# A change to a kernel

A Trainium2 kernel in Tile for eight cores. Each change is traced through the code before it is run; then its result is given, and at the end why.

## The inputs

From the reference program:

~~~python
D_MODEL = 1024
BATCH = 1
SEQ = 2048
DEPTH = 1
DEC_BATCH = 1
DEC_SEQ = 512
PAST_LEN = 128
N_MIXERS = 4
D_FF = 4 * D_MODEL
EPS = 1e-6
POOL_WINDOWS = (2, 4, 8, 16)
N_POOL_GROUPS = len(POOL_WINDOWS)
POOL_GROUP = D_MODEL // N_POOL_GROUPS
CONV_WIDTH = 31
SGU_WIDTH = D_MODEL
SGU_HEADS = 4
SGU_HEAD_DIM = SGU_WIDTH // SGU_HEADS
SGU_CHUNK = 128
FNET_GROUPS = 4
FNET_GROUP = D_MODEL // FNET_GROUPS
N_POOL_LAYERS = (DEPTH - 0 + N_MIXERS - 1) // N_MIXERS
N_CONV_LAYERS = (DEPTH - 1 + N_MIXERS - 1) // N_MIXERS
N_SGU_LAYERS = (DEPTH - 2 + N_MIXERS - 1) // N_MIXERS
N_FNET_LAYERS = (DEPTH - 3 + N_MIXERS - 1) // N_MIXERS
kernel_name = "interleaved_pool_conv_sgu_fourier_encoder"
_drawn_inputs = setup_float32
def setup_float32(seed: int = 0) -> dict:
    key = jax.random.key(0)
    ks = jax.random.split(key, 32)
    D = D_MODEL
    def nrm(k, shape, scale):
        return jax.random.normal(k, shape, jnp.float32) * scale
    def gain(k, shape):
        return 1.0 + 0.05 * jax.random.normal(k, shape, jnp.float32)
    return {
        "x_prompt": nrm(ks[0], (BATCH, SEQ, D), 1.0),
        "x_sample": nrm(ks[1], (DEC_BATCH, DEC_SEQ, D), 1.0),
        "norm_mix_g": gain(ks[2], (DEPTH, D)),
        "norm_mlp_g": gain(ks[3], (DEPTH, D)),
        "w_up": nrm(ks[4], (DEPTH, D, D_FF), D ** -0.5),
        "w_down": nrm(ks[5], (DEPTH, D_FF, D), D_FF ** -0.5),
        "final_norm_g": gain(ks[6], (D,)),
        "pool_w": nrm(ks[7], (N_POOL_LAYERS, N_POOL_GROUPS, POOL_GROUP, POOL_GROUP), POOL_GROUP ** -0.5),
        "pool_scale": gain(ks[8], (N_POOL_LAYERS, D)),
        "conv_w_in": nrm(ks[9], (N_CONV_LAYERS, D, 2 * D), D ** -0.5),
        "conv_b_in": nrm(ks[10], (N_CONV_LAYERS, 2 * D), 0.02),
        "conv_dw": nrm(ks[11], (N_CONV_LAYERS, CONV_WIDTH, D), CONV_WIDTH ** -0.5),
        "conv_dw_b": nrm(ks[12], (N_CONV_LAYERS, D), 0.02),
        "conv_ln_g": gain(ks[13], (N_CONV_LAYERS, D)),
        "conv_ln_b": nrm(ks[14], (N_CONV_LAYERS, D), 0.02),
        "conv_w_out": nrm(ks[15], (N_CONV_LAYERS, D, D), D ** -0.5),
        "conv_b_out": nrm(ks[16], (N_CONV_LAYERS, D), 0.02),
        "sgu_w_in": nrm(ks[17], (N_SGU_LAYERS, D, 2 * SGU_WIDTH), D ** -0.5),
        "sgu_b_in": nrm(ks[18], (N_SGU_LAYERS, 2 * SGU_WIDTH), 0.02),
        "sgu_ln_g": gain(ks[19], (N_SGU_LAYERS, SGU_WIDTH)),
        "sgu_ln_b": nrm(ks[20], (N_SGU_LAYERS, SGU_WIDTH), 0.02),
        "sgu_ws": nrm(ks[21], (N_SGU_LAYERS, SGU_HEADS, SGU_CHUNK, SGU_CHUNK), SGU_CHUNK ** -0.5),
        "sgu_bs": gain(ks[22], (N_SGU_LAYERS, SGU_HEADS, SGU_CHUNK)),
        "sgu_w_out": nrm(ks[23], (N_SGU_LAYERS, SGU_WIDTH, D), SGU_WIDTH ** -0.5),
        "sgu_b_out": nrm(ks[24], (N_SGU_LAYERS, D), 0.02),
        "fnet_w_out": nrm(ks[25], (N_FNET_LAYERS, D, D), D ** -0.5),
        "fnet_b_out": nrm(ks[26], (N_FNET_LAYERS, D), 0.02),
    }
def setup_float32(seed=0):
    import zlib
    import numpy as np
    out = dict(_drawn_inputs(seed))
    spreads = {}
    factors = {}
    for name, (base, spread) in spreads.items():
        noise = np.random.default_rng([zlib.crc32(name.encode()), seed]).standard_normal(out[name].shape)
        drawn = base * np.exp(spread * noise) if base else spread * noise
        out[name] = __import__('jax').numpy.asarray(drawn.astype(out[name].dtype))
    for name, factor in factors.items():
        out[name] = (out[name] * factor).astype(out[name].dtype)
    return out
def setup_inputs():
    return {k: jnp.asarray(v).astype(jnp.bfloat16) for k, v in setup_float32(0).items()}
~~~

## The kernel

This version passes the check below.

~~~python
from contextlib import ExitStack
import ml_dtypes
import numpy as np
import concourse.bass as bass
from concourse import mybir
from concourse.libnrt import PhysicalAddress, get_dma_mask_from_physical, physical_to_logical_core_id
D = 1024
F = 4096
S_P = 2048
S_S = 512
NP_ = 256
NS_ = 64
NT = NP_ + NS_
WINS = (2, 4, 8, 16)
EPS = 1e-6
KT = D // 128
FT = F // 128
DS = D // 2 + 1
ROWS = (128, 128, 112)
REACH = (((0, 136, 0),), ((120, 256, 0),), ((0, 8, 0), (248, 320, 8)))
WID = (136, 136, 80)
BOFF = (0, 4 * WID[0], 4 * (WID[0] + WID[1]))
NBAND = 4 * sum(WID)
TOEP = 144
NSTAT = 4 * TOEP + 128
NEND = 4 * WID[2] + NS_
def input_shard_spec():
    return {}
def _rank0_of(arm):
    first = arm.logical - arm.logical % 8
    for k in range(128):
        if physical_to_logical_core_id(k, arm.node_id_4) == first:
            return PhysicalAddress.from_phys(k, node_id=arm.node_id_4)
    raise AssertionError(first)
def _inside(g, t, lo, hi, win):
    a, b = np.maximum(t - win // 2, lo), np.minimum(t + win // 2, hi)
    return (g >= a) & (g < b), b - a
def _table():
    r, t = np.arange(128)[:, None], np.arange(TOEP)[None] - 8
    stat = [_inside(r, t, -999, 999, win)[0] / win - (r == t) for win in WINS] + [np.eye(128)]
    ends = np.zeros((8, ROWS[2], NEND), np.float32)
    for pid in range(8):
        own = 256 * pid
        rows_s = min(max(64 * pid - 8, 0), S_S - 80) + np.arange(80)[:, None]
        rows_p = np.concatenate([max(own - 8, 0) + np.arange(16), min(own + 248, S_P - 16) + np.arange(16)])[:, None]
        cols_s = 64 * pid + np.arange(64)[None]
        cols_p = own + np.concatenate([np.arange(8), 248 + np.arange(8)])[None]
        mine = (rows_p >= own) & (rows_p < own + 256)
        for w, win in enumerate(WINS):
            o = w * WID[2]
            full, cnt = _inside(rows_s, cols_s, 0, S_S, win)
            ends[pid, :80, o + 16:o + 80] = full / cnt - (rows_s == cols_s)
            full, cnt = _inside(rows_p, cols_p, 0, S_P, win)
            ends[pid, 80:, o:o + 16] = full / cnt - mine * _inside(rows_p, cols_p, -9999, 9999, win)[0] / win
        ends[pid, :80, 4 * WID[2]:] = rows_s == cols_s
    return np.concatenate(stat, 1).astype(ml_dtypes.bfloat16), ends.astype(ml_dtypes.bfloat16)
def kernel(tc, ins, outs):
    nc = tc.nc
    bf, f32 = mybir.dt.bfloat16, mybir.dt.float32
    AF, OP = mybir.ActivationFunctionType, mybir.AluOpType
    ENG = mybir.EngineType
    ts = bass.ts
    stat_np, ends_np = _table()
    stat_t = nc.inline_tensor(stat_np, name="band_table")
    ends_t = nc.inline_tensor(ends_np, name="ends_table")
    x_p, x_s = ins["x_prompt"][0], ins["x_sample"][0]
    w_up = ins["w_up"][0].rearrange("(k p) f -> p k f", p=128)
    w_dn = ins["w_down"][0].rearrange("(k p) d -> p k d", p=128)
    pool_w = ins["pool_w"][0].rearrange("g (c p) e -> p (g c) e", p=128)
    out_p, out_s = outs[0][0], outs[1][0]
    with ExitStack() as st:
        E = st.enter_context
        c = E(tc.sbuf_pool(name="c", bufs=1))
        wup_pool = E(tc.sbuf_pool(name="wup", bufs=5))
        wk = E(tc.sbuf_pool(name="wk", bufs=3))
        ps = E(tc.psum_pool(name="ps", bufs=8))
        pro = tc.sbuf_pool(name="pro", bufs=1)
        pr = pro.__enter__()
        def bank():
            return ps.tile([128, 512], f32, name="mm")
        pw = pr.tile([128, 8, 256], bf, name="pw")
        gv = pr.tile([24, 128], bf, name="gv")
        scb = pr.tile([128, D], bf, name="scb")
        xt = [pr.tile([128, D], bf, name=f"xt{r}") for r in range(3)]
        stat = c.tile([128, NSTAT], bf, name="stat")
        ends = pr.tile([ROWS[2], NEND], bf, name="ends")
        for i, n in enumerate(("norm_mix_g", "norm_mlp_g")):
            nc.gpsimd.dma_start(out=gv[8 * i:8 * i + 8], in_=ins[n][0].rearrange("(k p) -> k p", p=128))
        nc.gpsimd.dma_start(out=gv[16:24], in_=ins["final_norm_g"].rearrange("(k p) -> k p", p=128))
        for arm in tc.SwitchCoreId([ENG.SP]):
            rank = arm.logical % 8
            own, s0 = 256 * rank, min(max(64 * rank - 8, 0), S_S - 80)
            before, after = max(own - 8, 0), min(own + 248, S_P - 16)
            nc.sync.dma_start(out=xt[0][:], in_=x_p[own:own + 128, :])
            nc.sync.dma_start(out=xt[1][:], in_=x_p[own + 128:own + 256, :])
            nc.sync.dma_start(out=xt[2][0:80], in_=x_s[s0:s0 + 80, :])
            nc.sync.dma_start(out=xt[2][80:96], in_=x_p[before:before + 16, :])
            nc.sync.dma_start(out=xt[2][96:112], in_=x_p[after:after + 16, :])
            nc.sync.dma_start(out=stat[:], in_=stat_t[:, :])
            nc.sync.dma_start(out=ends[:], in_=ends_t[rank])
        for a, b in ((0, 512), (512, D)):
            nc.sync.dma_start(out=scb[:, a:b], in_=ins["pool_scale"][0:1, a:b].to_broadcast([128, b - a]))
            nc.sync.dma_start(out=pw[:, a // 128:b // 128], in_=pool_w[:, a // 128:b // 128])
        wub = []
        wdn = c.tile([128, FT, D], bf, name="wdn")
        def load_up(b):
            t = wup_pool.tile([128, KT, 512], bf, name="wub")
            for h in range(2 if b == 0 else 1):
                ks = slice(4 * h, 4 * h + 4) if b == 0 else slice(0, KT)
                nc.sync.dma_start(out=t[:, ks], in_=w_up[:, ks, ts(b, 512)])
            wub.append(t)
        for b in range(FT // 4):
            load_up(b)
        for h in range(2):
            for b in range(4):
                nc.sync.dma_start(out=wdn[:, ts(b, 8), ts(h, 512)], in_=w_dn[:, ts(b, 8), ts(h, 512)])
        pid = nc.sync.partition_id()
        ident = stat[:, 4 * TOEP:4 * TOEP + 128]
        warm = c.tile([128, 512], bf, name="warm")
        nc.vector.memset(warm[:], 1.0)
        ones = warm[:, 0:128]
        epst = c.tile([128, 1], f32, name="epst")
        nc.vector.memset(epst[:], EPS)
        ssq = pr.tile([128, 6], f32, name="ssq")
        nc.vector.memset(ssq[:], 1.0)
        rest = pr.tile([128, 3], f32, name="rest")
        rms = pr.tile([128, 4], f32, name="rms")
        nc.scalar.activation(out=rms[:, 3:4], in_=epst[:], func=AF.Sqrt)
        gcol = c.tile([128, 24], f32, name="gcol")
        pws = pr.tile([128, 8, 256], bf, name="pws")
        diag = c.tile([128, KT, 128], bf, name="diag")
        junk = pr.tile([128, D], bf, name="junk")
        junk2 = pr.tile([128, D], bf, name="junk2")
        s1 = pr.tile([128, 3], f32, name="s1")
        band = pr.tile([128, NBAND], bf, name="band")
        dT = pr.tile([128, KT, NT], bf, name="dT")
        sq2 = pr.tile([128, KT, NT], bf, name="sq2")
        pad = [c.tile([128, 128], bf, name=f"pad{i}") for i in range(4)]
        x2g = c.tile([128, KT, NT], bf, name="x2g")
        x2r = c.tile([128, KT, NT], bf, name="x2r")
        a2T = c.tile([128, FT, NT], bf, name="a2T")
        s2b = c.tile([128, NT], f32, name="s2b")
        rms2 = c.tile([128, NT], f32, name="rms2")
        def dve_square(r, part, a, b):
            nc.vector.scalar_tensor_tensor(out=junk2[0:ROWS[r], a:b], in0=xt[r][0:ROWS[r], a:b], scalar=1.0,
                                           in1=xt[r][0:ROWS[r], a:b], op0=OP.mult, op1=OP.mult,
                                           accum_out=ssq[0:ROWS[r], part:part + 1])
        def act_square(r, part, a, b):
            nc.scalar.activation(out=junk[0:ROWS[r], a:b], in_=xt[r][0:ROWS[r], a:b], func=AF.Square,
                                 accum_out=ssq[0:ROWS[r], part:part + 1])
        def invert(r):
            nc.vector.reciprocal(s1[0:ROWS[r], r:r + 1], rms[0:ROWS[r], r:r + 1])
        def scale_band(r, eng):
            n = ROWS[r]
            to = band[0:n, BOFF[r]:BOFF[r] + 4 * WID[r]]
            fr = ends[:, 0:4 * WID[2]]
            if r < 2:
                to = to.rearrange("p (w c) -> p w c", w=4)
                fr = stat[:, 0:4 * TOEP].rearrange("p (w c) -> p w c", w=4)[:, :, 8 - 8 * r:8 - 8 * r + WID[r]]
            if eng is nc.scalar:
                eng.activation(out=to, in_=fr, func=AF.Copy, scale=s1[0:n, r:r + 1])
            else:
                eng.tensor_scalar(out=to, in0=fr, scalar1=s1[0:n, r:r + 1], scalar2=None, op0=OP.mult)
        with tc.manual_schedule(engines={ENG.PE, ENG.DVE, ENG.Activation, ENG.Pool}):
            wp = bank()
            def spin(n):
                for i in range(n):
                    nc.tensor.matmul(wp[:], lhsT=ones, rhs=warm[:], start=True, stop=True)
            spin(10)
            def scale_pool(eng, a, n):
                eng.tensor_tensor(
                    out=pws[:, a:a + n].rearrange("p (g c) e -> p g c e", c=2),
                    in0=pw[:, a:a + n].rearrange("p (g c) e -> p g c e", c=2),
                    in1=scb[:, 128 * a:128 * (a + n)].rearrange("p (g c e) -> p g c e", g=n // 2, c=1).to_broadcast([128, n // 2, 2, 256]),
                    op=OP.mult)
            px, pd = {}, {}
            def place(e):
                px[e] = bank()
                for r, (a, b) in enumerate(((0, 128), (128, 256), (256, 320))):
                    rhs = ident if r < 2 else ends[0:80, 4 * WID[2]:]
                    n = ROWS[r] if r < 2 else 80
                    nc.tensor.matmul(px[e][:, a:b], lhsT=xt[r][0:n, ts(e, 128)], rhs=rhs,
                                     start=(r == 0), stop=False, skip_group_check=True)
            def root(r):
                n = ROWS[r]
                nc.scalar.activation(out=rms[0:n, r:r + 1], in_=ssq[0:n, 2 * r:2 * r + 1], func=AF.Sqrt, scale=1.0 / D, bias=rest[0:n, r:r + 1])
            def share(r):
                n = ROWS[r]
                nc.vector.tensor_scalar(out=rest[0:n, r:r + 1], in0=ssq[0:n, 2 * r + 1:2 * r + 2], scalar1=1.0 / D, scalar2=EPS, op0=OP.mult, op1=OP.add)
            for r, part in enumerate((512, 512, 640)):
                act_square(r, 2 * r, 0, part)
                dve_square(r, 2 * r + 1, part, D)
                if r == 1:
                    share(0)
                    root(0)
            share(1)
            share(2)
            gps = bank()
            nc.tensor.matmul(gps[:, 0:24], lhsT=gv[:], rhs=ident[0:24, 0:24], start=True, stop=True)
            root(1)
            root(2)
            nc.scalar.activation(out=gcol[:], in_=gps[:, 0:24], func=AF.Copy)
            invert(0)
            scale_band(0, nc.vector)
            invert(1)
            invert(2)
            scale_band(1, nc.vector)
            scale_band(2, nc.vector)
            scale_pool(nc.vector, 0, 2)
            for g in range(1, 4):
                scale_pool(nc.gpsimd, 2 * g, 2)
            def pooled(k, r):
                for i, (a, b, o) in enumerate(REACH[r]):
                    o += BOFF[r] + (k // 2) * WID[r]
                    nc.tensor.matmul(pd[k][:, a:b], lhsT=xt[r][0:ROWS[r], ts(k, 128)], rhs=band[0:ROWS[r], o:o + b - a],
                                     start=(r == 0), stop=(r == 2 and i == 1), skip_group_check=True)
            def drain_pooled(k):
                if k % 2:
                    nc.scalar.activation(out=dT[:, k], in_=pd[k][:, 0:NT], func=AF.Copy, scale=gcol[:, k:k + 1])
                else:
                    nc.vector.tensor_scalar(out=dT[:, k], in0=pd[k][:, 0:NT], scalar1=gcol[:, k:k + 1], scalar2=None, op0=OP.mult)
            def fold(b, a):
                nc.vector.tensor_tensor(out=sq2[:, a], in0=sq2[:, a], in1=sq2[:, b], op=OP.add)
            def mix(e):
                g = e // 2
                for cc in range(2):
                    nc.tensor.matmul(px[e][:, 0:NT], lhsT=pws[:, 2 * g + cc, ts(e % 2, 128)], rhs=dT[:, 2 * g + cc],
                                     start=False, stop=(cc == 1), skip_group_check=True)
                nc.scalar.activation(out=x2r[:, e], in_=px[e][:, 0:NT], func=AF.Copy)
                nc.vector.tensor_scalar(out=x2g[:, e], in0=x2r[:, e], scalar1=gcol[:, 8 + e:9 + e], scalar2=None, op0=OP.mult)
                if e % 2 or e == 6:
                    nc.vector.tensor_tensor(out=sq2[:, e], in0=x2r[:, e], in1=x2r[:, e], op=OP.mult)
                    if e == 3:
                        fold(1, 0)
                else:
                    nc.gpsimd.tensor_tensor(out=sq2[:, e], in0=x2r[:, e], in1=x2r[:, e], op=OP.mult)
            place(0)
            place(1)
            for k in range(6):
                pd[k] = bank()
            for r in range(3):
                for k in range(6):
                    pooled(k, r)
                    if r == 2:
                        drain_pooled(k)
            zz = []
            def up_k(ft, k):
                b = wub[ft // 4]
                nc.tensor.matmul(zz[ft][:, 0:NT], lhsT=b[:, k, ts(ft % 4, 128)], rhs=x2g[:, k], start=(k == 0), stop=(k == KT - 1))
            def more_pooled(k):
                pd[k] = bank()
                for r in range(3):
                    pooled(k, r)
                drain_pooled(k)
            mix(0)
            mix(1)
            more_pooled(6)
            place(2)
            mix(2)
            more_pooled(7)
            place(3)
            mix(3)
            zz.append(bank())
            zz.append(bank())
            for e in range(4, KT):
                place(e)
                for ft in range(2):
                    up_k(ft, e - 4)
                mix(e)
            for k in range(4, KT):
                for ft in range(2):
                    up_k(ft, k)
            for j in range(KT):
                nc.gpsimd.tensor_scalar(out=diag[:, j], in0=ident, scalar1=gcol[:, 16 + j:17 + j], scalar2=None, op0=OP.mult)
            for t in pad:
                nc.gpsimd.memset(t[:], 0.0)
            def up_evac(ft):
                t = wk.tile([128, NT], bf, name="relu")
                nc.vector.scalar_tensor_tensor(out=t[:], in0=zz[ft][:, 0:NT], scalar=0.0, in1=s2b[:], op0=OP.max, op1=OP.mult)
                nc.scalar.activation(out=a2T[:, ft], in_=t[:], func=AF.Square)
            def up(ft):
                zz.append(bank())
                for k in range(KT):
                    up_k(ft, k)
            fold(7, 6)
            fold(5, 4)
            fold(6, 4)
            fold(3, 2)
            fold(2, 0)
            up(2)
            q = bank()
            for i, e in enumerate((0, 4)):
                nc.tensor.matmul(q[:, 0:NT], lhsT=ones, rhs=sq2[:, e], start=(i == 0), stop=(i == 1))
            nc.scalar.activation(out=rms2[:], in_=q[:, 0:NT], func=AF.Sqrt, scale=1.0 / D, bias=epst[:])
            nc.vector.reciprocal(s2b[:], rms2[:])
            for ft in range(3):
                up_evac(ft)
            for ft in range(3, FT):
                up(ft)
                up_evac(ft)
            pro.__exit__(None, None, None)
            rvp = E(tc.sbuf_pool(name="rvp", bufs=1, reuse_waits="tile"))
            near = [rvp.tile([128, 3, D], bf, name=f"near{i}") for i in range(2)]
            far = [rvp.tile([128, 4, D], bf, name=f"far{i}") for i in range(2)]
            near.append(rvp.tile([128, 2, DS], f32, name="near2"))
            far.append(rvp.tile([128, 2, DS], f32, name="far2"))
            os_near = rvp.tile([128, 2, D], bf, name="os_near")
            os_far = rvp.tile([128, 2, D], bf, name="os_far")
            ysend = rvp.tile([64, DS], f32, name="ysend")
            ysend_y = ysend[:].bitcast(bf)
            nc.gpsimd.memset(near[2][:], 0.0)
            nc.gpsimd.memset(far[2][:], 0.0)
            shared = [t[:] for t in near + far]
            cc = E(tc.collective(replica_groups=[list(range(8))], shared_outs=shared, sems=7))
            GROUPS = (((1, 2, 3, 4, 5, 6, 7),), ((1, 2), (3, 4, 5), (6, 7)), ((1, 2), (3, 4, 5), (6, 7)))
            FIRST = (0, 1, 4)
            def slot(ci, r):
                if ci < 2:
                    return near[ci][:, r - 1] if r < 4 else far[ci][:, r - 4]
                if r < 4:
                    return near[2][64:128, 0] if r == 3 else near[2][64 * (r - 1):64 * r, 1]
                return far[2][64 * (r % 2):64 * (r % 2) + 64, (r - 4) // 2]
            def send(ci, src, a, b, first=False, last=False):
                for arm in tc.SwitchCoreId([ENG.Pool]):
                    rank = arm.logical % 8
                    if rank == 0:
                        if first:
                            cc.wait_entry_barrier(synchronizes=shared)
                        if last:
                            for g, ranks in enumerate(GROUPS[ci]):
                                cc.wait_inc(cc.sems[FIRST[ci] + g], (3 if ci == 2 else 1) * sum(16 if r < 4 else 8 for r in ranks),
                                            acquire=[near[0][:], far[0][:]] if ci == 0 else [slot(ci, r) for r in ranks])
                        continue
                    to = _rank0_of(arm)
                    dst = slot(ci, rank)[:, a:b]
                    sem = cc.sems[FIRST[ci] + [g for g, ranks in enumerate(GROUPS[ci]) if rank in ranks][0]]
                    cc.remote_dma(dst, src[:, a:b], remote_sem=sem, pid=to.pnc, routing_id=to.rid,
                                  dma_engine_mask=get_dma_mask_from_physical(arm.pa.phys, to.phys))
            def gather(ci, yo):
                send(ci, yo, 0, D, first=(ci == 0), last=True)
                first = pid == 0
                dst = out_p.rearrange("(r c p) d -> c p r d", c=2, p=128)[ci]
                nc.sync.dma_start(out=dst[:, 0], in_=yo[:], cond=first)
                if ci == 0:
                    nc.sync.dma_start(out=dst[:, 1:4], in_=near[0][:], cond=first)
                    nc.sync.dma_start(out=dst[:, 4:8], in_=far[0][:], cond=first)
                    return
                nc.sync.dma_start(out=dst[:, 1:3], in_=near[1][:, 0:2], cond=first)
                nc.sync.dma_start(out=dst[:, 3], in_=near[1][:, 2], cond=first)
                nc.sync.dma_start(out=dst[:, 4:6], in_=far[1][:, 0:2], cond=first)
                nc.sync.dma_start(out=dst[:, 6:8], in_=far[1][:, 2:4], cond=first)
            def down(j, c0, n, mid):
                m = bank()
                fuse = c0 == 256 and j == KT - 1
                if fuse:
                    nc.tensor.matmul(m[:, 0:n], lhsT=ident, rhs=x2r[:, j, c0:c0 + n], start=True, stop=False)
                for f in range(FT):
                    nc.tensor.matmul(m[:, 0:n], lhsT=wdn[:, f, ts(j, 128)], rhs=a2T[:, f, c0:c0 + n],
                                     start=(f == 0 and not fuse), stop=(f == FT - 1))
                    if f == (16 if n == 128 else 24 if j < 2 else 18) and mid:
                        mid()
                u = wk.tile([128, 128], bf, name="u") if n == 128 else pad[j % 2]
                sq = pad[2] if fuse else wk.tile([128, 128], bf, name="sq")
                if fuse:
                    nc.scalar.activation(out=sq[:, 0:n], in_=m[:, 0:n], func=AF.Square)
                    nc.scalar.activation(out=u[:, 0:n], in_=m[:, 0:n], func=AF.Copy)
                else:
                    nc.vector.tensor_tensor(out=u[:, 0:n], in0=m[:, 0:n], in1=x2r[:, j, c0:c0 + n], op=OP.add)
                    nc.scalar.activation(out=sq[:, 0:n], in_=u[:, 0:n], func=AF.Square)
                return u, sq
            def post(j, n, u, sq, y, ss, acc):
                if j == 0:
                    nc.gpsimd.tensor_copy(acc[0][:, 0:n], sq[:, 0:n])
                elif j < KT - 1:
                    nc.gpsimd.tensor_tensor(out=acc[j == KT - 2][:, 0:n], in0=acc[0][:, 0:n], in1=sq[:, 0:n], op=OP.add)
                else:
                    nc.tensor.matmul(ss[:, 0:1], lhsT=acc[1][:], rhs=ones[:, 0:1], start=True, stop=False)
                    nc.tensor.matmul(ss[:, 0:1], lhsT=sq[:], rhs=ones[:, 0:1], start=False, stop=True)
                nc.tensor.matmul(y[j // 4][:, ts(j % 4, 128)], lhsT=u[:], rhs=diag[:, j], start=True, stop=True)
            def root3(n, ss):
                r3 = wk.tile([128, 1], f32, name="r3")
                nc.scalar.activation(out=r3[0:n], in_=ss[0:n, 0:1], func=AF.Sqrt, scale=1.0 / D, bias=epst[0:n])
                return r3
            def finish(ci, n, y, ss, yo):
                r3 = root3(n, ss)
                s3 = wk.tile([128, 1], f32, name="s3")
                nc.vector.reciprocal(s3[0:n], r3[0:n])
                def rest():
                    nc.scalar.activation(out=yo[:, 0:512], in_=y[0][0:n], func=AF.Copy, scale=s3[0:n])
                    nc.vector.tensor_scalar(out=yo[:, 512:1024], in0=y[1][0:n], scalar1=s3[0:n], scalar2=None, op0=OP.mult)
                    gather(ci, yo)
                later.append(rest)
            def scale_rows(eng, to, fr):
                s3 = fr[:, D // 2:DS]
                fr = fr.bitcast(bf)
                if eng is nc.scalar:
                    eng.activation(out=to, in_=fr[:, 0:D], func=AF.Copy, scale=s3)
                else:
                    eng.tensor_scalar(out=to, in0=fr[:, 0:D], scalar1=s3, scalar2=None, op0=OP.mult)
            def sample_post(j, y, ss):
                if j == 3:
                    nc.scalar.activation(out=ysend_y[:, 0:512], in_=y[0][0:64], func=AF.Copy)
                    send(2, ysend, 0, 256)
                elif j == 5:
                    nc.scalar.activation(out=ysend_y[:, 512:768], in_=y[1][0:64, 0:256], func=AF.Copy)
                elif j == 6:
                    nc.scalar.activation(out=ysend_y[:, 768:896], in_=y[1][0:64, 256:384], func=AF.Copy)
                    send(2, ysend, 256, 448)
                elif j == 7:
                    r3 = root3(64, ss)
                    nc.vector.tensor_copy(ysend_y[:, 896:D], y[1][0:64, 384:512])
                    nc.vector.reciprocal(ysend[:, D // 2:DS], r3[0:64])
                    send(2, ysend, 448, DS, last=True)
                    first = pid == 0
                    dst = out_s.rearrange("(s q) d -> q s d", q=128)
                    scale_rows(nc.vector, os_near[0:64, 0], ysend[:])
                    nc.sync.dma_start(out=out_s[0:64], in_=os_near[0:64, 0], cond=first)
                    scale_rows(nc.vector, os_near[:, 1], near[2][:, 1])
                    nc.sync.dma_start(out=out_s[64:192], in_=os_near[:, 1], cond=first)
                    scale_rows(nc.scalar, os_near[64:128, 0], near[2][64:128, 0])
                    scale_rows(nc.vector, os_far[:, 0], far[2][:, 0])
                    nc.sync.dma_start(out=dst[:, 2], in_=os_far[:, 0], cond=first)
                    scale_rows(nc.vector, os_far[:, 1], far[2][:, 1])
                    nc.sync.dma_start(out=out_s[192:256], in_=os_near[64:128, 0], cond=first)
                    nc.sync.dma_start(out=dst[:, 3], in_=os_far[:, 1], cond=first)
            pend, later = None, []
            for ci, (c0, n) in enumerate(((0, 128), (128, 128), (256, 64))):
                y = (bank(), bank())
                ss = bank()
                yo = c.tile([n, D], bf, name=f"yo{ci}") if ci < 2 else None
                acc = (wk.tile([128, 128], f32, name="acc"), wk.tile([128, 128], bf, name="accb") if ci < 2 else pad[3])
                for j in range(KT):
                    u, sq = down(j, c0, n, pend)
                    while later:
                        later.pop()()
                    def pend(a=(j, n, u, sq, y, ss, acc), b=(ci, n, y, ss, yo), last=(j == KT - 1)):
                        post(*a)
                        if b[0] == 2:
                            sample_post(a[0], a[4], a[5])
                        elif last:
                            finish(*b)
            pend()
~~~

## The check

Each version is built for the chip and then run in the instruction-level simulator with its race detector on. The run must end, and the outputs must be finite and agree with the reference within bounds. A version can fail by a data race, a semaphore race, a deadlock, NaN or inf, wrong values, a read of memory that it has not written, or a refusal by the build. The simulator fills memory that was never written with NaN and refuses most reads of bytes that still belong to an earlier tile. Tile gives a tile its slot at its first write; tiles of one tag take their slots in the order in which the code first writes them, while other ready work may be reordered; a deadlock over slots is found when the kernel is built. The race detector takes semaphore waits and drains, with what follows from them, as order. Queue order serves between TensorE's matmuls and transposes, except in the row-tile case below; on another engine it does not order a compute instruction's write after an earlier compute instruction's read, whatever the distance. It also counts as data races, when nothing orders them, two engines on one PSUM bank and 32-partition quadrant, reads included; two matmuls from different row tiles of one tiling mode into one bank and quadrant; and two Pool instructions in which different Q7 cores both read or both write the same 16 partitions, the cores being counted from each operand's start partition. A wait on an engine's compute instruction covers its earlier compute instructions. Most reads of SBUF or PSUM bytes last written under another tensor's name are refused, padding included.

## Change 1, to the kernel above

~~~diff
--- before.py
+++ after.py
@@ -355,8 +355,14 @@
                 if fuse:
                     nc.tensor.matmul(m[:, 0:n], lhsT=ident, rhs=x2r[:, j, c0:c0 + n], start=True, stop=False)
                 for f in range(FT):
-                    nc.tensor.matmul(m[:, 0:n], lhsT=wdn[:, f, ts(j, 128)], rhs=a2T[:, f, c0:c0 + n],
+                    if n == 128:
+                        nc.tensor.matmul(m[:, 0:n], lhsT=wdn[:, f, ts(j, 128)], rhs=a2T[:, f, c0:c0 + n],
                                      start=(f == 0 and not fuse), stop=(f == FT - 1))
+                    else:
+                        for ff in (2 * (f % 16), 2 * (f % 16) + 1):
+                            h = f // 16
+                            nc.tensor.matmul(m[:, h * 32:h * 32 + 32], lhsT=wdn[:, ff, ts(j, 128)], rhs=a2T[:, ff, c0 + h * 32:c0 + h * 32 + 32],
+                                     start=(ff == 0 and not fuse), stop=(ff == FT - 1 and (not fuse or h == 1)))
                     if f == (16 if n == 128 else 24 if j < 2 else 18) and mid:
                         mid()
                 u = wk.tile([128, 128], bf, name="u") if n == 128 else pad[j % 2]
~~~

### Trace

1. The diff has one hunk, in `down`, inside `for f in range(FT)`.
 - For `n == 128` the old matmul is only re-indented.
 - For `n == 64` (ci = 2) each `f` issues two matmuls, `ff = 2*(f%16)` and `2*(f%16)+1`, into `m[:, h*32:h*32+32]` with `h = f//16`. It touches the bank behind `m`, reads `wdn` and `a2T`, and sets new start and stop flags. No tag, semaphore, pool or SBUF tile changes.

2. Coverage by hand, n = 64.
 - f = 0: h = 0, ff = 0, 1, columns 0:32. f = 8: ff = 16, 17. f = 15: ff = 30, 31.
 - f = 16: h = 1, ff = 0, 1, columns 32:64. f = 31: ff = 30, 31.
 - Each half therefore receives all 32 values of `ff` once: 64 matmuls of 32 columns in place of 32 of 64 columns. The contraction is complete.

3. Operands. The rhs is `a2T[:, ff, c0 + h * 32:c0 + h * 32 + 32]`, which is tokens 256:288 and 288:320; NT is 320, so it ends exactly at the row end. Input column c lands in output column c - 256, as before. lhsT is `wdn[:, ff, ts(j, 128)]`, 128 by 128, starting at partition 0, so there is no row tile other than the full one. The output is fp32 in one bank, at most 64 columns. Legal.

4. Flags for j = 0..6, where `fuse` is false. `start=(ff == 0 and not fuse)` is true at f = 0 and again at f = 16. Does the second start destroy columns 0:32? The Trainium skill's PSUM page says `first_mm` clears the bits of the whole bank in the written quadrants, but not the data. The first half got its last addend at f = 15, ff = 31, with stop set, and nothing adds to it later. Columns 32:64 then overwrite at ff = 0 and add for ff = 1..31, since their bits are set by that first matmul. The two groups are sequential, never open together. Correct sums, closed by `h = f // 16`.

5. Flags for j = 7, where `fuse` holds (`c0 == 256 and j == KT - 1`). The identity matmul writes `m[:, 0:n]`, columns 0:64, with start=True, stop=False; it sets all the bits of both halves. Every later matmul has start=False, so both halves add onto x2r. Would a start at ff = 0 have wiped the residual? It is suppressed by `not fuse`. The stop is given once, at f = 31, because of `h == 1`, so h = 1 does not continue after a stop.

6. Is that stop a trouble, as it names only columns 32:64 while the start named 0:64? The PSUM page says `last_mm` behaves as 0x0, so the values are unaffected. A check of groups exists, as `skip_group_check=True` appears elsewhere and not here. Every accumulating slice lies inside the columns opened by the identity matmul, in the same bank; there is one start and, at the end, one stop. Whether the check follows banks or bytes is not printed. By bank it closes; by bytes columns 0:32 would remain open at the read. This stays a residual risk without evidence of failure.

7. The `mid()` calls sit after the inner loop, at f = 24 for j < 2 and f = 18 otherwise, when h = 1 is part done. `post` then issues matmuls into `y` and `ss`, which are other tiles and so other banks. They cannot clear the bits of `m`. For ci = 2 and j = 0, `mid` is the closing post of ci = 1, still at one call per `down`. The order of the sends and of the slots is unchanged.

8. Readers of `m`. For j < 7, VectorE reads `m[:, 0:n]`; for j = 7 ScalarE reads it twice. Both reads come after the last matmul in the code, and the range overlaps both halves. Could a wait cover only the first half? The read's range includes 32:64, whose last writer is the last matmul, and the TensorE page says matmuls complete in program order. No engine shares the bank while PE still writes. Reading data whose bits were cleared by a later start is also harmless: `y[j // 4]` takes four starts in one bank before it is read whole.

9. Slots and initialisation. `m` remains one `bank()` per `down`, first written where it was before. Columns 0:64 are all written before the read. `u` is still `pad[j % 2]`, with the same columns. No new name is read; `h` and `ff` are local to `down`.

10. Weighing: coverage, flags, indices, order and banks all close. The riskiest access is the second start into a bank holding a finished half; it closes by the sequential halves and by `first_mm` leaving data alone. The only open point is the group check on the fused tile, with one stop for the bank. The forecast is a pass, with a refusal as the next most likely result.

Verdict before the run: it passes the check (chance of passing: 86 in 100).

### Result

The version passed the check.

## Why change 1 passed

A near version read memory that it had not written, or went out of bounds:

~~~text
concourse.bass_interp.WorkerFailure: Worker process crashed during simulation: 2 (exit code 1), 6 (exit code 1)
Worker 2 raised RuntimeError: Attempt to read data for psum tensor mm_5572 (id: 77) accessed memory that's potentially conflicting with
- mm_5334 (line 80, id: 68)
(The other workers' errors are in this exception's `raised`, and on stderr.)
~~~

From that version to this one:

~~~diff
--- before.py
+++ after.py
@@ -356,6 +356,12 @@
                     nc.tensor.matmul(m[:, 0:n], lhsT=ident, rhs=x2r[:, j, c0:c0 + n], start=True, stop=False)
                 for f in range(FT):
-                    nc.tensor.matmul(m[:, 0:(n if n==128 else 32)], lhsT=wdn[:, f, ts(j, 128)], rhs=a2T[:, f, c0:c0 + (n if n==128 else 32)],
+                    if n == 128:
+                        nc.tensor.matmul(m[:, 0:n], lhsT=wdn[:, f, ts(j, 128)], rhs=a2T[:, f, c0:c0 + n],
                                      start=(f == 0 and not fuse), stop=(f == FT - 1))
+                    else:
+                        for ff in (2 * (f % 16), 2 * (f % 16) + 1):
+                            h = f // 16
+                            nc.tensor.matmul(m[:, h * 32:h * 32 + 32], lhsT=wdn[:, ff, ts(j, 128)], rhs=a2T[:, ff, c0 + h * 32:c0 + h * 32 + 32],
+                                     start=(ff == 0 and not fuse), stop=(ff == FT - 1 and (not fuse or h == 1)))
                     if f == (16 if n == 128 else 24 if j < 2 else 18) and mid:
                         mid()
~~~

The riskiest place is which columns of `m` are written before they are read. For ci = 2, `n` is 64, and both `in0=m[:, 0:n]` (j < 7) and the two activations for j = 7 read `m[:, 0:n]`.

The near version wrote only `m[:, 0:(n if n==128 else 32)]`. For j < 7, columns 32:64 of that bank were therefore never written under the new tile's name and still belonged to an earlier `mm` tile. That fits the message: a read of `mm_5572` conflicting with `mm_5334`. For j = 7 the identity matmul writes 0:64, so the refusal likely came at a j < 7.

Here `h = f // 16` runs over 0 and 1, and `m[:, h * 32:h * 32 + 32]` covers 0:32 and then 32:64. With `ff in (2 * (f % 16), 2 * (f % 16) + 1)` each half gets all 32 contraction tiles.

The second start, at f = 16, clears the bits of the whole bank but not its data (the Trainium skill's PSUM page). The first half is already complete at f = 15, so its sums stand. For j = 7, `not fuse` suppresses both starts, so both halves add onto the residual.

The deciding rule, that most reads of another tile's bytes are refused, comes from the check's text and the message.

On a chip. No chip run of this version is shown, and a pass in the simulator leaves that open.

The trace in hindsight. The forecast was right. Steps 2, 4 and 8 decided it: every half receives ff = 0..31, the second start finds a finished half, and the read of 0:64 finds both halves written. Recounted: 64 matmuls of 32 columns, f = 15 giving ff = 30, 31, and tokens ending at 320. One aside in step 8 is too wide: for ci = 2, `y[1]` is never read whole but in three parts, after j = 5, 6 and 7. Only `y[0]` and the tiles of ci < 2 are read whole after four starts, so the conclusion of that step stands. Step 6 left the group check open, resting on an unprinted rule; the result settles that this fused group, with its single stop on columns 32:64, is accepted. It does not show whether the check goes by bank or by bytes.

To carry over. When a matmul output is split into column slices, check that the slices cover every column later read from that tile, and that a later start in the same bank comes only after the earlier slice's last accumulation.
